# Moving the MLA query/key gains from GpSimd to VectorE, trimming the rope pass and its semaphore counts, and draining the first head's transposes earlier on ScalarE

A Trainium2 kernel in raw Bass, reviewed for correctness before it was run.

## The reference

~~~python
import math, functools
import jax, jax.numpy as jnp
from jax import lax
import numpy as np
D_MODEL = 1024
BATCH = 1
SEQ = 128
DEPTH = 2
DEC_BATCH = 1
DEC_SEQ = 512
PAST_LEN = 128
GRID_W = 64
H_A = 6
DA = 32
V_A = 2 * DA
W_B = 256
CONV_W = 3
H_C = 6
NOPE_C = 64
ROPE_C = 32
QK_C = NOPE_C + ROPE_C
V_C = 64
Q_RANK = 192
KV_RANK = 128
IN_COLS = 2 * H_A * 2 * DA + H_A * V_A + 3 * W_B + Q_RANK + KV_RANK + ROPE_C
MIX_W = H_A * V_A + W_B + H_C * V_C
D_FF = 2816
N_EXPERTS = 8
TOP_K = 2
MOE_FF = 1024
N_DENSE = (DEPTH + 1) // 2
N_MOE = DEPTH // 2
ROPE_THETA = 10000.0
Q_BLOCK = 128
EPS = 1e-6
F32 = jnp.float32
kernel_name = 'hybrid_diffattn_shortconv_mla_denoise_step'
def rmsnorm(x, g):
    xf = x.astype(F32)
    y = xf * lax.rsqrt(jnp.mean(xf * xf, axis=-1, keepdims=True) + EPS)
    return (y * g.astype(F32)).astype(x.dtype)
def split_in(proj):
    sizes = (H_A * 2 * DA, H_A * 2 * DA, H_A * V_A, W_B, W_B, W_B, Q_RANK, KV_RANK, ROPE_C)
    outs = []
    start = 0
    for s in sizes:
        outs.append(proj[..., start:start + s])
        start += s
    return outs
def grid_positions(T):
    t = jnp.arange(T, dtype=jnp.int32)
    return (t // GRID_W).astype(F32), (t % GRID_W).astype(F32)
def axial_rope(x, rows, cols):
    half = x.shape[-1] // 2
    n = half // 2
    inv = jnp.power(ROPE_THETA, -jnp.arange(n, dtype=F32) / n)
    shape = (rows.shape[0],) + (1,) * (x.ndim - 3) + (n,)
    def rot(xh, pos):
        ang = pos[:, None] * inv[None, :]
        cos = jnp.cos(ang).reshape(shape).astype(x.dtype)
        sin = jnp.sin(ang).reshape(shape).astype(x.dtype)
        x1, x2 = xh[..., :n], xh[..., n:]
        return jnp.concatenate([x1 * cos - x2 * sin, x1 * sin + x2 * cos], axis=-1)
    return jnp.concatenate([rot(x[..., :half], rows), rot(x[..., half:], cols)], axis=-1)
def rope_tail(x, rows, cols):
    return jnp.concatenate([x[..., :NOPE_C], axial_rope(x[..., NOPE_C:], rows, cols)], axis=-1)
def sweep_query_blocks(fn, q):
    B, T = q.shape[:2]
    nb = T // Q_BLOCK
    qb = jnp.moveaxis(q.reshape((B, nb, Q_BLOCK) + q.shape[2:]), 1, 0)
    out = jnp.moveaxis(lax.map(fn, qb), 0, 1)
    return out.reshape((B, T) + out.shape[3:])
def diff_attention(q, k, v, lam):
    scale = DA ** -0.5
    def block(qb):
        s = jnp.einsum('bqhcd,bkhcd->bhcqk', qb, k).astype(F32) * scale
        p = jax.nn.softmax(s, axis=-1)
        w = p[:, :, 0] - lam * p[:, :, 1]
        return jnp.einsum('bhqk,bkhe->bqhe', w.astype(v.dtype), v)
    return sweep_query_blocks(block, q)
def softmax_attention(q, k, v):
    scale = QK_C ** -0.5
    def block(qb):
        s = jnp.einsum('bqhd,bkhd->bhqk', qb, k).astype(F32) * scale
        p = jax.nn.softmax(s, axis=-1)
        return jnp.einsum('bhqk,bkhe->bqhe', p.astype(v.dtype), v)
    return sweep_query_blocks(block, q)
def conv3_centred(u, w, b):
    L = u.shape[-2]
    pad = [(0, 0)] * (u.ndim - 2) + [(1, 1), (0, 0)]
    up = jnp.pad(u, pad)
    return up[..., 0:L, :] * w[0] + up[..., 1:L + 1, :] * w[1] + up[..., 2:L + 2, :] * w[2] + b
def mla_keys(ckv_n, k_rope, w_kb, w_vb, knorm_c):
    B, S = ckv_n.shape[:2]
    k_nope = (ckv_n @ w_kb).reshape(B, S, H_C, NOPE_C)
    v = (ckv_n @ w_vb).reshape(B, S, H_C, V_C)
    k_r = jnp.broadcast_to(k_rope[:, :, None, :], (B, S, H_C, ROPE_C))
    k = rmsnorm(jnp.concatenate([k_nope, k_r], axis=-1), knorm_c)
    return k, v
def swiglu(x, wg, wu, wd):
    return (jax.nn.silu(x @ wg) * (x @ wu)) @ wd
def moe_ffn(x, router_w, wg, wu, wd):
    B, T, D = x.shape
    xt = x.reshape(B * T, D)
    logits = (xt @ router_w).astype(F32)
    topv, topi = lax.top_k(logits, TOP_K)
    gates = jax.nn.softmax(topv, axis=-1)
    combine = jnp.sum(jax.nn.one_hot(topi, N_EXPERTS, dtype=F32) * gates[..., None], axis=1).astype(x.dtype)
    out = jnp.zeros_like(xt)
    for e in range(N_EXPERTS):
        out = out + combine[:, e:e + 1] * swiglu(xt, wg[e], wu[e], wd[e])
    return out.reshape(B, T, D)
def token_mixer(h, lw, lam, l_init, ctx):
    B, T, _ = h.shape
    a_q, a_k, a_v, b_b, b_c, b_x, c_q, c_kv, c_kr = split_in(h @ lw['w_in'])
    q_a = rmsnorm(a_q.reshape(B, T, H_A, 2, DA), lw['qnorm_a'])
    k_a = rmsnorm(a_k.reshape(B, T, H_A, 2, DA), lw['knorm_a'])
    v_a = a_v.reshape(B, T, H_A, V_A)
    q_c = rmsnorm((rmsnorm(c_q, lw['norm_qa']) @ lw['w_qb']).reshape(B, T, H_C, QK_C), lw['qnorm_c'])
    ckv_n = rmsnorm(c_kv, lw['norm_kva'])
    k_c, v_c = mla_keys(ckv_n, c_kr, lw['w_kb'], lw['w_vb'], lw['knorm_c'])
    u = b_c * b_x
    if ctx is None:
        state = (k_a, v_a, ckv_n, c_kr)
        ka_all, va_all, kc_all, vc_all = k_a, v_a, k_c, v_c
        conv = conv3_centred(u, lw['conv_w'], lw['conv_b'])
    else:
        state = None
        rows, cols = grid_positions(T)
        q_a = axial_rope(q_a, rows, cols)
        k_a = axial_rope(k_a, rows, cols)
        q_c = rope_tail(q_c, rows, cols)
        k_c = rope_tail(k_c, rows, cols)
        ctx_k, ctx_v, ctx_ckv, ctx_kr = ctx
        kc_ctx, vc_ctx = mla_keys(ctx_ckv, ctx_kr, lw['w_kb'], lw['w_vb'], lw['knorm_c'])
        ka_all = jnp.concatenate([ctx_k, k_a], axis=1)
        va_all = jnp.concatenate([ctx_v, v_a], axis=1)
        kc_all = jnp.concatenate([kc_ctx, k_c], axis=1)
        vc_all = jnp.concatenate([vc_ctx, v_c], axis=1)
        rows_n = T // GRID_W
        conv = conv3_centred(u.reshape(B, rows_n, GRID_W, W_B), lw['conv_w'], lw['conv_b']).reshape(B, T, W_B)
    o_a = diff_attention(q_a, ka_all, va_all, lam)
    o_a = rmsnorm(o_a, lw['subln_a']) * (1.0 - l_init)
    o_c = softmax_attention(q_c, kc_all, vc_all)
    o_b = b_b * conv
    y = jnp.concatenate([o_a.reshape(B, T, H_A * V_A), o_b, o_c.reshape(B, T, H_C * V_C)], axis=-1) @ lw['w_out']
    return y, state
def trunk_layer(x, mod, lw, lam, l_init, ffn, ctx):
    shift1, scale1, gate1, shift2, scale2, gate2 = jnp.split(mod, 6, axis=-1)
    h = rmsnorm(x, lw['norm_mix']) * (1 + scale1) + shift1
    y, state = token_mixer(h, lw, lam, l_init, ctx)
    x = x + gate1 * y
    h = rmsnorm(x, lw['norm_ffn']) * (1 + scale2) + shift2
    x = x + gate2 * ffn(h)
    return x, state
def setup_inputs(seed: int = 0) -> dict:
    key = jax.random.key(seed)
    ks = iter(jax.random.split(key, 64))
    def nrm(shape, scale=1.0):
        return scale * jax.random.normal(next(ks), shape, jnp.float32)
    def gain(shape):
        return 1.0 + 0.05 * nrm(shape)
    s = D_MODEL ** -0.5
    return {
        'x_prompt': nrm((BATCH, SEQ, D_MODEL)),
        'x_sample': nrm((DEC_BATCH, DEC_SEQ, D_MODEL)),
        'cache_diff_k': nrm((DEC_BATCH, DEPTH, PAST_LEN, H_A, 2, DA)),
        'cache_diff_v': nrm((DEC_BATCH, DEPTH, PAST_LEN, H_A, V_A)),
        'cache_mla_ckv': nrm((DEC_BATCH, DEPTH, PAST_LEN, KV_RANK)),
        'cache_mla_krope': nrm((DEC_BATCH, DEPTH, PAST_LEN, ROPE_C)),
        'c': nrm((DEC_BATCH, D_MODEL)),
        'c_ctx': nrm((D_MODEL,)),
        'w_ada': nrm((DEPTH, D_MODEL, 6 * D_MODEL), 0.5 * s),
        'b_ada': nrm((DEPTH, 6 * D_MODEL), 0.02),
        'norm_mix': gain((DEPTH, D_MODEL)),
        'norm_ffn': gain((DEPTH, D_MODEL)),
        'w_in': nrm((DEPTH, D_MODEL, IN_COLS), s),
        'qnorm_a': gain((DEPTH, DA)),
        'knorm_a': gain((DEPTH, DA)),
        'lambda_q1': nrm((DEPTH, DA), 0.1),
        'lambda_k1': nrm((DEPTH, DA), 0.1),
        'lambda_q2': nrm((DEPTH, DA), 0.1),
        'lambda_k2': nrm((DEPTH, DA), 0.1),
        'subln_a': gain((DEPTH, V_A)),
        'conv_w': nrm((DEPTH, CONV_W, W_B), CONV_W ** -0.5),
        'conv_b': nrm((DEPTH, W_B), 0.02),
        'norm_qa': gain((DEPTH, Q_RANK)),
        'w_qb': nrm((DEPTH, Q_RANK, H_C * QK_C), Q_RANK ** -0.5),
        'norm_kva': gain((DEPTH, KV_RANK)),
        'w_kb': nrm((DEPTH, KV_RANK, H_C * NOPE_C), KV_RANK ** -0.5),
        'w_vb': nrm((DEPTH, KV_RANK, H_C * V_C), KV_RANK ** -0.5),
        'qnorm_c': gain((DEPTH, QK_C)),
        'knorm_c': gain((DEPTH, QK_C)),
        'w_out': nrm((DEPTH, MIX_W, D_MODEL), MIX_W ** -0.5),
        'ffn_w_gate': nrm((N_DENSE, D_MODEL, D_FF), s),
        'ffn_w_up': nrm((N_DENSE, D_MODEL, D_FF), s),
        'ffn_w_down': nrm((N_DENSE, D_FF, D_MODEL), D_FF ** -0.5),
        'router_w': nrm((N_MOE, D_MODEL, N_EXPERTS), s),
        'moe_w_gate': nrm((N_MOE, N_EXPERTS, D_MODEL, MOE_FF), s),
        'moe_w_up': nrm((N_MOE, N_EXPERTS, D_MODEL, MOE_FF), s),
        'moe_w_down': nrm((N_MOE, N_EXPERTS, MOE_FF, D_MODEL), MOE_FF ** -0.5),
    }
def reference(x_prompt, x_sample, cache_diff_k, cache_diff_v, cache_mla_ckv, cache_mla_krope, c, c_ctx,
              w_ada, b_ada, norm_mix, norm_ffn, w_in, qnorm_a, knorm_a, lambda_q1, lambda_k1, lambda_q2,
              lambda_k2, subln_a, conv_w, conv_b, norm_qa, w_qb, norm_kva, w_kb, w_vb, qnorm_c, knorm_c,
              w_out, ffn_w_gate, ffn_w_up, ffn_w_down, router_w, moe_w_gate, moe_w_up, moe_w_down):
    xp = x_prompt
    xs = x_sample
    st_k, st_v, st_ckv, st_kr = [], [], [], []
    for l in range(DEPTH):
        lw = {
            'w_in': w_in[l], 'w_out': w_out[l], 'norm_mix': norm_mix[l], 'norm_ffn': norm_ffn[l],
            'qnorm_a': qnorm_a[l], 'knorm_a': knorm_a[l], 'subln_a': subln_a[l],
            'conv_w': conv_w[l], 'conv_b': conv_b[l],
            'norm_qa': norm_qa[l], 'w_qb': w_qb[l], 'norm_kva': norm_kva[l],
            'w_kb': w_kb[l], 'w_vb': w_vb[l], 'qnorm_c': qnorm_c[l], 'knorm_c': knorm_c[l],
        }
        l_init = 0.8 - 0.6 * math.exp(-0.3 * l)
        lam = (jnp.exp(jnp.sum(lambda_q1[l].astype(F32) * lambda_k1[l].astype(F32)))
               - jnp.exp(jnp.sum(lambda_q2[l].astype(F32) * lambda_k2[l].astype(F32))) + l_init)
        i = l // 2
        if l % 2 == 0:
            ffn = functools.partial(swiglu, wg=ffn_w_gate[i], wu=ffn_w_up[i], wd=ffn_w_down[i])
        else:
            ffn = functools.partial(moe_ffn, router_w=router_w[i], wg=moe_w_gate[i], wu=moe_w_up[i], wd=moe_w_down[i])
        mod_ctx = (jax.nn.silu(c_ctx)[None, :] @ w_ada[l] + b_ada[l])[:, None, :]
        mod_lat = (jax.nn.silu(c) @ w_ada[l] + b_ada[l])[:, None, :]
        xp, st = trunk_layer(xp, mod_ctx, lw, lam, l_init, ffn, None)
        st_k.append(st[0])
        st_v.append(st[1])
        st_ckv.append(st[2])
        st_kr.append(st[3])
        ctx = (cache_diff_k[:, l], cache_diff_v[:, l], cache_mla_ckv[:, l], cache_mla_krope[:, l])
        xs, _ = trunk_layer(xs, mod_lat, lw, lam, l_init, ffn, ctx)
    new_diff_k = jnp.stack(st_k, axis=1)
    new_diff_v = jnp.stack(st_v, axis=1)
    new_mla_ckv = jnp.stack(st_ckv, axis=1)
    new_mla_krope = jnp.stack(st_kr, axis=1)
    return (xp, xs, new_diff_k, new_diff_v, new_mla_ckv, new_mla_krope)
_drawn_inputs = setup_inputs
def setup_inputs(seed=0):
    import zlib
    import numpy as np
    out = dict(_drawn_inputs(seed))
    spreads = {}
    factors = {'cache_mla_ckv': 4.728,
     'cache_mla_krope': 8.0,
     'qnorm_a': 8.0,
     'lambda_q1': 8.0,
     'lambda_k1': 7.572,
     'lambda_q2': 8.0,
     'lambda_k2': 5.39,
     'subln_a': 3.91,
     'conv_b': 8.0,
     'norm_qa': 8.0,
     'qnorm_c': 8.0,
     'knorm_c': 8.0}
    for name, (base, spread) in spreads.items():
        noise = np.random.default_rng([zlib.crc32(name.encode()), seed]).standard_normal(out[name].shape)
        drawn = base * np.exp(spread * noise) if base else spread * noise
        out[name] = __import__('jax').numpy.asarray(drawn.astype(out[name].dtype))
    for name, factor in factors.items():
        out[name] = (out[name] * factor).astype(out[name].dtype)
    return out
~~~

## The kernel before

This version passed the check below.

Parts that the change does not touch are left out, as marked.

~~~python
import math
from contextlib import ExitStack
import numpy as np
import concourse.bass as bass
from concourse import mybir
P = 128
D_MODEL, KC = 1024, 8
CTX, LAT = 128, 512
TOK = CTX + LAT
NT = TOK // P
HALF = TOK // 2
DEPTH = 2
HEADS = 6
DA, VA_W = 32, 64
NOPE, ROPE_W = 64, 32
QK = NOPE + ROPE_W
Q_RANK, KV_RANK = 192, 128
QR = Q_RANK // 2
A_W = HEADS * 2 * DA
W_B = 256
C_W = Q_RANK + KV_RANK + ROPE_W
IN_COLS = 3 * A_W + 3 * W_B + C_W
B_COL = 3 * A_W
C_COL = B_COL + 3 * W_B
PROJ = [(0, A_W), (A_W, A_W), (C_COL, C_W), (2 * A_W, A_W)]
D_FF, EXPERTS, MOE_FF = 2816, 8, 1024
GRID_W = 64
EPS = 1e-6
KEYS = 5 * P
KT_TILES = 6
RAW_SLOTS = 4
UNIT = 2048
ADA_COLS = 512
HEAD_COLS = 5 * D_MODEL
ADA_BLOCKS = HEAD_COLS // ADA_COLS
N_ADA = 2 * ADA_BLOCKS
MOD_HEAD = HEAD_COLS // P
N_DOTS = DEPTH * 48 - MOD_HEAD
DOT_BUFS = 3
U_CONV, U_QKV, U_LATENT, U_OUT, U_FFN = 0, 3, 11, 12, 16
ROUND = 12
DENSE_ROUNDS = 2
TAIL_FF = D_FF - DENSE_ROUNDS * MOE_FF
TAIL_PAIRS = TAIL_FF // 256
FFN_UNITS = [DENSE_ROUNDS * ROUND + 2 * TAIL_PAIRS + 4, 0]
LAYER_U = [0, U_FFN + FFN_UNITS[0]]
STRIP = 32
EARLY_BLOCKS = 2 * D_MODEL // ADA_COLS
LATE_BLOCKS = ADA_BLOCKS - EARLY_BLOCKS
A_RAW, LATE_RAW = 2 * EARLY_BLOCKS, 3
WINDOW = STRIP + 2 * (max(EARLY_BLOCKS, LATE_BLOCKS) - 1)
N_VEC = 74
SMALL_W = HEADS * QK * 2 + 2 * A_W
R_MIX, R_FFN, R_BADA, R_CW, R_CB, R_QA, N_ROWS = 0, 8, 16, 64, 70, 72, 74
G_QA, G_KA, G_SUB, G_KV, G_QC, G_KC, G_W = 0, 32, 64, 128, 256, 352, 448
M_SHIFT1, M_SCALE1, M_GATE1, M_SHIFT2, M_SCALE2, M_GATE2 = 0, 8, 16, 24, 32, 40
NORMS = 26
ITEMS = 2 * HEADS * NT
A_ITEMS = HEADS * NT
SCORES = 3 * HEADS * NT
TURNS = 9 * HEADS
K_SUM, K_ROOT, K_NORM, K_OUT = A_ITEMS + 4, A_ITEMS + 14, A_ITEMS + 16, ITEMS - NT - 1
TILE_ORDER = [1, 2, 3, 4, 0]
TOP_K = 2
X_CHUNKS = {1: 0, 2: 4 + 4 * DENSE_ROUNDS, 3: 8 + 4 * DENSE_ROUNDS}
MT = EXPERTS + (TOP_K * TOK - EXPERTS) // P
SLOTS = MT * P
M_RAW, M_SPLIT = 5, 4
# ... lines 69 to 73 left out
STAGES = stage_order()
FIRST_UNIT = {stage: 4 * i for i, stage in enumerate(STAGES)}
M_UNITS = 4 * len(STAGES)
# ... lines 77 to 88 left out
HT_AT, SILU_AT, AT_AT, OUT_AT = moe_events()
MUL_AT = {FIRST_UNIT["up", i] + 4: i for i in range(MT)}
def products_before(u, parity=None):
    n = 0
    for v in range(u):
        r = v - LAYER_U[v >= LAYER_U[1]]
        if (r < U_QKV or r >= U_OUT) and (parity is None or v % 2 == parity):
            n += 1
    return n
# ... lines 98 to 125 left out
def trunk_program(nc, I, O):
    f32, f32r = mybir.dt.float32, mybir.dt.float32r
    ALU, ACT, AX = mybir.AluOpType, mybir.ActivationFunctionType, mybir.AxisListType
    nc_base = (nc.sbuf_base + 31) // 32 * 32
    ctx = ExitStack()
    with ctx:
        def at(name, shape, offset, dt=f32):
            return nc.alloc_sbuf_tensor_at(name, shape, dt, offset=nc_base + offset)
        OFF_X, OFF_RAW, OFF_SPLIT, OFF_H = 0, 20480, 53248, 86016
        OFF_R = OFF_H + 40960
        OFF_QC, OFF_E, OFF_OB = OFF_R + 35328, OFF_R + 46848, OFF_R + 62208
        OFF_U = OFF_R + 67328
        OFF_CN = OFF_U + 3200
        OFF_S = OFF_R + 77568
# ... lines 140 to 142 left out
        H = at("H", [P, 2, KC, TOK], OFF_H, f32r)
        MIX = at("MIX", [P, 2, KC, TOK], OFF_H, f32r)
        VC = at("VC", [P, KT_TILES, A_W], OFF_H)
        PT = [at(f"PT{i}", [P, KEYS], OFF_H + 32256 + 2560 * i) for i in range(2)]
        KCn = at("KCn", [P, KT_TILES, HEADS, QK], OFF_H + 18432)
        OFF_CT = OFF_H + 32256
        CQT = [at(f"CQT{i}", [QR, 2, 2, P], OFF_CT + 3072 * i, f32r) for i in range(2)]
        CKT = [at(f"CKT{i}", [P, 2, P], OFF_CT + 3072 * i + 2048, f32r) for i in range(2)]
        rope_c = at("rope_c", [P, HEADS, ROPE_W], OFF_CT + 6144)
        QA = at("QA", [P, NT, A_W], OFF_R)
        KA = at("KA", [P, KT_TILES, A_W], OFF_R + 7680)
        VA = at("VA", [P, KT_TILES, A_W], OFF_R + 16896)
        rope_a = at("rope_a", [P, A_W], OFF_R + 26112)
        QC = at("QC", [P, NT, HEADS, QK], OFF_QC)
        OC = at("OC", [P, NT, HEADS * QK], OFF_QC)[:, :, 0:A_W]
        WL = at("WL", [P, 2, SMALL_W], OFF_E, f32r)
        E = at("E", [P, 3, 2, KEYS], OFF_E)
        CONV = at("CONV", [P, 2, TOK], OFF_OB)
        UU = at("UU", [P, 2, TOK], OFF_U)
# ... lines 162 to 164 left out
        CC = at("CC", [P, KV_RANK + ROPE_W], OFF_U + 2560)
        ROWS = [at("ROWS", [P, ADA_COLS], OFF_U)[:, :], raw[3][:, 0:ADA_COLS]]
        HM = at("HM", [P, 2, TOK], OFF_U + 5120)
        SQB = at("SQB", [P, NT, A_W], OFF_U)
        SSO, RTO, NTO = (at(n, [P, NT * HEADS], OFF_U + 7680 + 128 * i) for i, n in enumerate(("SSO", "RTO", "NTO")))
        CN = at("CN", [P, NT, C_W], OFF_CN)
        KS = at("KS", [P, KT_TILES, 2, 4, DA], OFF_H + 9216)
        QT = [at(f"QT{s}", [P, 2, TOK], OFF_SPLIT + s * 16384, f32r) for s in range(2)]
        KT = [at(f"KT{s}", [P, 2, KT_TILES * P], OFF_SPLIT + s * 16384 + 5120, f32r) for s in range(2)]
        QS = [at(f"QS{s}", [P, NT, 2, 4, DA], OFF_SPLIT + s * 16384 + 11264) for s in range(2)]
        LT = [at(f"LT{s}", [QK, (NT + KT_TILES) * P], OFF_SPLIT + s * 16384) for s in range(2)]
        ACTB = at("ACTB", [P, 2, KC, TOK], OFF_R, f32r)
        SG = at("SG", [P, 2, TOK], OFF_R + 61440)
        AT = at("AT", [P, 2, TOK], OFF_R + 66560)
        RW = at("RW", [P, KC * EXPERTS], OFF_R + 71680)
        RWS = at("RWS", [P, 2, KC * EXPERTS], OFF_R + 71936, f32r)
        LGT = at("LGT", [EXPERTS, TOK], OFF_R + 67328)
        LG = at("LG", [P, NT, EXPERTS], OFF_R + 72448)
        TOP = at("TOP", [P, NT, 8], OFF_R + 72608)
        IDX = at("IDX", [P, NT, 8], OFF_R + 72768, mybir.dt.uint32)
        IDXF = at("IDXF", [P, NT, 8], OFF_R + 72928)
        GT = at("GT", [P, NT, 4], OFF_R + 73088)
        CB = at("CB", [P, 2, NT, EXPERTS], OFF_R + 73184)
# ... lines 188 to 190 left out
        HT = [at(f"HT{i}", [P, 2, KC, P], 8192 * i, f32r) for i in range(2)]
        MSG = at("MSG", [P, MOE_FF], 16384)
        XTM = at("XTM", [P, NT, D_MODEL], OFF_R)
        HTM = at("HTM", [P, NT, D_MODEL], OFF_R + 20480)
        MACT = at("MACT", [P, MOE_FF], OFF_R + 20480)
        MAT = [at(f"MAT{i}", [P, 2, KC, P], OFF_R + 24576 + 8192 * i, f32r) for i in range(2)]
        GROW = at("GROW", [P, 2, D_MODEL], OFF_R + 40960)
        HIN = [at(f"HIN{i}", [P, D_MODEL], OFF_R + 49152 + 4096 * i) for i in range(2)]
        MOUT = [at(f"MOUT{i}", [P, D_MODEL], OFF_R + 57344 + 4096 * i) for i in range(2)]
        TRI, IDR = at("TRI", [P, P], OFF_R + 65536), at("IDR", [P, P], OFF_R + 66048, f32r)
        THR, TIO = at("THR", [P, EXPERTS, NT], OFF_R + 69888), at("TIO", [P, MT], OFF_R + 70048)
        MC = at("MC", [P, NT + 1, EXPERTS], OFF_R + 73504)
        MM = at("MM", [P, NT, EXPERTS], OFF_R + 73696)
        GE = at("GE", [P, EXPERTS, NT], OFF_R + 73856)
        NTL, CUM, BASE, ONE8 = (at(n, [P, EXPERTS], OFF_R + 74016 + 32 * i)
                                for i, n in enumerate(("NTL", "CUM", "BASE", "ONE8")))
        POS = at("POS", [P, NT, EXPERTS], OFF_R + 74144)
        PR = at("PR", [P, TOP_K, NT, EXPERTS], OFF_R + 74304)
        SL = at("SL", [P, TOP_K * NT], OFF_R + 74624)
        SLI = at("SLI", [P, TOP_K * NT], OFF_R + 74688, mybir.dt.uint32)
        ET, ETF = at("ET", [P, MT, EXPERTS], OFF_R + 74752), at("ETF", [P, MT], OFF_R + 75296)
        ETI = at("ETI", [P, MT], OFF_R + 75392, mybir.dt.int32)
        YLOW, YHIGH = at("YLOW", [P, NT, D_MODEL], OFF_X), at("YHIGH", [P, NT, D_MODEL], OFF_RAW)
        SLG = at("SLG", [P, TOP_K, NT], OFF_R + 75488, mybir.dt.uint32)
        LOWER = at("LOWER", [P, NT], OFF_R + 75552)
        GLH = at("GLH", [P, TOP_K, 2, NT], OFF_R + 75584)
        CROW = at("CROW", [P, 2, D_MODEL], OFF_R + 40960)
        DOTW = [at(f"DOTW{i}", [P, D_MODEL], OFF_R + 49152 + 4096 * i) for i in range(DOT_BUFS)]
        DOTS = at("DOTS", [P, D_MODEL], OFF_R + 71680)
        ZERO = at("ZERO", [P, D_MODEL // 4], OFF_R + 75776)
        HS = nc.dram_tensor("rows_of_slots", (SLOTS, D_MODEL), f32, kind="Internal").ap()
        YS = nc.dram_tensor("outs_of_slots", (SLOTS, D_MODEL), f32, kind="Internal").ap()
        LB = at("LB", [P, DEPTH, 4, DA], OFF_R + 35328)
        araw = raw + [at(f"araw{i}", [P, UNIT], OFF_R + UNIT * 4 * (i - RAW_SLOTS)) for i in range(RAW_SLOTS, A_RAW)]
        XSQ = at("XSQ", [P, KC, TOK], OFF_R + 36864)
        XACC = at("XACC", [P, TOK], OFF_U)
# ... lines 227 to 232 left out
        MOD = small("MOD", DEPTH * 48 * 2)[:, :].rearrange("p (l m v) -> p l m v", l=DEPTH, v=2)
        GS = small("GS", DEPTH * 2 * KC * 2)[:, :].rearrange("p (l n k v) -> p l n k v", l=DEPTH, n=2, v=2)
        VEC = small("VEC", DEPTH * N_ROWS)[:, :].rearrange("p (l r) -> p l r", l=DEPTH)
        ROPE = small("ROPE", 4 * 64)[:, :].rearrange("p (t s d) -> p t s d", t=4, s=2)
        GR = small("GR", DEPTH * G_W)[:, :].rearrange("p (l g) -> p l g", l=DEPTH)
        CSIL = small("CSIL", 2 * KC)[:, :].rearrange("p (v k) -> p k v", v=2)
        COND = [at("COND", [P, KC, WINDOW], OFF_R + 62464)[:, :, :],
                raw[3][:, ADA_COLS:ADA_COLS + KC * WINDOW].rearrange("p (k n) -> p k n", k=KC)]
        SEL = small("SEL", 2 * LATE_BLOCKS)
        LAM, LTMP = small("LAM", DEPTH), small("LTMP", DEPTH * 2)
        SS, SSC = small("SS", 24), small("SSC", 4)
        RT, RTC = small("RT", 24), small("RTC", 4)
        NT_ = small("NT_", 24)
        NM, SM, RC, CNEG = small("NM", 6), small("SM", 6), small("RC", 6), small("CNEG", 3)
        iota8, eps = small("iota8", 8), small("eps", 1)
        XMEAN, XROOT, XTMP = small("XMEAN", NT), small("XROOT", NT), small("XTMP", NT)
        XWARM = small("XWARM", 1)
        assert nc_base + s_off[0] <= nc.sbuf_usable_end, (nc_base + s_off[0], nc.sbuf_usable_end)
        PS = ctx.enter_context(nc.psum_tensor("PS", [P, 8, 512], f32))
        PSF = PS[:, :, :].rearrange("p b n -> p (b n)")
        XSUM = PS[:, 0, HALF:HALF + NT]
        XRSTD = [PS[:, 4, 0:CTX], PS[:, 5, 0:LAT]]
# ... lines 255 to 266 left out
        S = {n: ctx.enter_context(nc.semaphore(n)) for n in names}
        ada_in = [ctx.enter_context(nc.semaphore(f"ada_in{i}")) for i in range(A_RAW)]
        late_in = [ctx.enter_context(nc.semaphore(f"late_in{i}")) for i in range(LATE_RAW)]
        raw_ready = [ctx.enter_context(nc.semaphore(f"raw_ready{i}")) for i in range(RAW_SLOTS)]
        piece_ready = [ctx.enter_context(nc.semaphore(f"piece_ready{i}")) for i in range(M_RAW)]
        dot_in = [ctx.enter_context(nc.semaphore(f"dot_in{i}")) for i in range(DOT_BUFS)]
        rows_in = [ctx.enter_context(nc.semaphore(f"rows_in{i}")) for i in range(2)]
        outs_stored = [ctx.enter_context(nc.semaphore(f"outs_stored{i}")) for i in range(2)]
        y_low_in = [ctx.enter_context(nc.semaphore(f"y_low_in{i}")) for i in range(NT)]
        y_in = [ctx.enter_context(nc.semaphore(f"y_in{i}")) for i in range(NT)]
# ... lines 277 to 285 left out
        V_RANGES = [(0, 0, CTX), (1, CTX, TOK)]
        HALVES = [[(0, 0, CTX), (1, CTX, HALF)], [(1, 0, HALF)]]
# ... lines 288 to 293 left out
        def _(sp):
# ... lines 295 to 313 left out
            for l in range(DEPTH):
# ... lines 315 to 358 left out
                for j in range(tail):
                    for i, name in enumerate(("ffn_w_gate", "ffn_w_up")):
                        c = first + j * 256
                        load(n + 2 * j + i, chunks(I[name][0])[:, :, c:c + 256], KC, 256)
# ... lines 363 to 366 left out
            sp.wait_ge(S["split_lo"], LAYER_U[1] + U_FFN)
            for i, (kind, tile) in enumerate(STAGES):
                owner = sp.value_load(ETI[0:1, tile:tile + 1], min_val=0, max_val=EXPERTS - 1)
                for j in range(4):
# ... lines 371 to 382 left out
            sp.wait_ge(S["y_out"], 16 * NT)
        @block.gpsimd
        def _(pool):
            ch = Chain(pool, S["pool"])
            nc.gpsimd.memset(ones[:, :], 1.0).then_inc(S["const_ready"], 1)
            ch.then(nc.gpsimd.memset(ident[:, :], 0.0))
            nc.gpsimd.affine_select(out=ident[:, :], in_=ident[:, :], compare_op=ALU.not_equal, fill=1.0, base=0,
                                    pattern=[[-1, P]], channel_multiplier=1).then_inc(S["const_ready"], 1)
            nc.gpsimd.memset(eps[:, :], EPS).then_inc(S["eps_ready"], 1)
            for e in range(8):
                nc.gpsimd.memset(iota8[:, e:e + 1], float(e)).then_inc(S["iota_ready"], 1)
            pool.dma_start(LB[:, :, :, :].rearrange("p l i d -> p (l i d)"),
                           I["lambdas"].broadcast_to([P, DEPTH * 4 * DA])).then_inc(S["lam_in"], 16)
            pool.dma_start(GR.rearrange("p l g -> p (l g)"), I["gains"].broadcast_to([P, DEPTH * G_W])).then_inc(
                S["lam_in"], 16)
            pool.dma_start(ROPE[:, :, :, :], I["rope"].rearrange("p (t s d) -> p t s d", t=4, s=2)).then_inc(
                S["lam_in"], 16)
            def gain_rope(l, buf, t, groups, d, col, scratch, rotate):
                x = buf
                gain = GR[:, l, col:col + d].unsqueeze(1).broadcast_to([P, groups, d])
                ins = nc.gpsimd.tensor_tensor(x, x, gain, ALU.mult)
                if not rotate:
                    ins.then_inc(S["roped"], 1)
                    return
                ch.then(ins)
                tail = x[:, :, d - ROPE_W:d]
                pairs = tail.rearrange("p g (h s n) -> p g h s n", h=2, s=2)
                out = scratch.rearrange("p g (h s n) -> p g h s n", h=2, s=2)
                cos, sin = ROPE[:, t - 1, 0, :], ROPE[:, t - 1, 1, :].rearrange("p (h s n) -> p h s n", h=2, s=2)
                for s in range(2):
                    ins = nc.gpsimd.tensor_tensor(
                        out[:, :, :, s, :], pairs[:, :, :, 1 - s, :],
                        sin[:, :, s, :].unsqueeze(1).broadcast_to([P, groups, 2, 8]), ALU.mult)
                ch.then(ins)
                ch.then(nc.gpsimd.tensor_tensor(tail, tail, cos.unsqueeze(1).broadcast_to([P, groups, ROPE_W]),
                                                ALU.mult))
                nc.gpsimd.tensor_tensor(tail, tail, scratch, ALU.add).then_inc(S["roped"], 1)
            pool.wait_ge(S["setup_done"], 1)
            pool.wait_ge(S["iota_ready"], 8)
            stores = 0
            for l in range(DEPTH):
                for m in range(2 * NT):
                    g, t = m // NT, m % NT
                    buf = QA if g == 0 else KA
                    pool.wait_ge(S["normed"], l * 21 + m + 1)
                    gain_rope(l, buf[:, t, :].rearrange("p (g d) -> p g d", d=DA), t, 2 * HEADS, DA,
                              (G_QA, G_KA)[g], rope_a[:, :].rearrange("p (g d) -> p g d", d=DA), t > 0)
                    if g == 1 and t == 0:
                        pool.wait_ge(S["roped"], l * 21 + NT + 1)
                        pool.dma_start(O["new_diff_k"][0, l].rearrange("s h c d -> s (h c d)"),
                                       KA[:, 0, :]).then_inc(S["stores"], 16)
                        stores += 16
                pool.wait_ge(S["proj_free"], l * 20 + 3 * NT + 1)
                pool.dma_start(O["new_diff_v"][0, l].rearrange("s h e -> s (h e)"), VA[:, 0, :]).then_inc(S["stores"], 16)
                stores += 16
# ... lines 438 to 441 left out
                def stack(h):
                    if h:
                        pool.wait_ge(S["turned"], l * TURNS + 6 * h)
                    for buf, stack_, hi, lo in ((QA, QS[h % 2], (0, 2), (1, 3)), (KA, KS, (0, 1), (2, 3))):
                        src = buf[:, :, h * 2 * DA:(h + 1) * 2 * DA].rearrange("p t (c d) -> p t c d", c=2)
                        nc.gpsimd.tensor_copy(stack_[:, :, :, hi[1], :].bitcast(f32r), src)
                        ch.then(nc.gpsimd.tensor_copy(stack_[:, :, :, hi[0], :].bitcast(f32r), src))
                        for row in lo:
                            ins = nc.gpsimd.tensor_tensor(stack_[:, :, :, row, :].bitcast(f32r), src,
                                                          stack_[:, :, :, 0, :], ALU.subtract)
                    ins.then_inc(S["stacked"], 1)
                pool.wait_ge(S["roped"], l * 21 + 2 * NT)
                pool.wait_ge(S["cache_loaded"], (l + 1) * 64)
                pool.wait_ge(S["unit_used"], LAYER_U[l] + U_LATENT)
                stack(0)
                tiles = [(i % 2, i // 2) for i in range(2 * NT)] + [(1, NT)]
                for i, (k, t) in enumerate(tiles):
                    pool.wait_ge(S["normed"], l * 21 + 2 * NT + i + 1)
                    gain_rope(l, KCn[:, t, :, :] if k else QC[:, t, :, :], t, HEADS, QK, G_KC if k else G_QC,
                              rope_c[:, :, :], 0 < t < 5)
                pool.wait_ge(S["stores"], stores)
                for h in range(1, HEADS):
                    stack(h)
                pool.wait_ge(S["o_stored"], l * ITEMS + A_ITEMS)
                for t in range(NT):
                    nc.gpsimd.tensor_tensor(SQB[:, t, :], QA[:, t, :], QA[:, t, :], ALU.mult).then_inc(S["subln_sq"], 1)
                for t in range(NT):
                    pool.wait_ge(S["subln_done"], l * NT + t + 1)
                    v = QA[:, t, :].rearrange("p (h e) -> p h e", e=VA_W)
                    gain = GR[:, l, G_SUB:G_SUB + VA_W].unsqueeze(1).broadcast_to([P, HEADS, VA_W])
                    nc.gpsimd.tensor_tensor(v, v, gain, ALU.mult).then_inc(S["subln_gained"], 1)
                if l == 0:
                    pool.wait_ge(S["mix_lo"], 10)
                    for v, name in enumerate(("c_ctx", "c")):
                        src = I[name].unsqueeze(0) if v == 0 else I[name]
                        pool.dma_start(CROW[:, v, :], src.broadcast_to([P, D_MODEL])).then_inc(S["crow_in"], 16)
                    pool.wait_ge(S["h_lo"], 2 * KC)
                    ch.then(nc.gpsimd.memset(ZERO[:, :], 0.0))
                    for n in range(N_DOTS):
                        if n >= DOT_BUFS:
                            pool.wait_ge(S["dot_used"], n - DOT_BUFS + 1)
                        pool.dma_start(DOTW[n % DOT_BUFS][:, :], I["w_ada_rows"][n]).then_inc(dot_in[n % DOT_BUFS], 16)
                        if n % 3 == 2 and n // 3 < MT:
                            i = n // 3
                            pool.dma_start(HS[i * P:(i + 1) * P, :].rearrange("p (a n) -> p a n", a=4),
                                           ZERO[:, :].unsqueeze(1).broadcast_to([P, 4, D_MODEL // 4])).then_inc(
                                S["zeroed"], 16)
            pool.wait_ge(S["stores"], stores)
            pool.wait_ge(S["mix_lo"], 20)
            pool.wait_ge(S["conv_lo"], 2)
            ch.then(nc.gpsimd.memset(TRI[:, :], 0.0))
            nc.gpsimd.affine_select(out=TRI[:, :], in_=TRI[:, :], compare_op=ALU.is_ge, fill=1.0, base=0,
                                    pattern=[[-1, P]], channel_multiplier=1).then_inc(S["tables_ready"], 1)
            for j in range(NT):
                ins = nc.gpsimd.memset(THR[:, :, j:j + 1], float(j * P))
            for i in range(MT):
                ins = nc.gpsimd.memset(TIO[:, i:i + 1], float(i))
            ins.then_inc(S["tables_ready"], 1)
            pool.wait_ge(S["slots_ready"], 1)
# ... lines 501 to 518 left out
        N_ROW_LOADS = 3
# ... lines 520 to 525 left out
        def mixer_act(A, act, l, base, split_hi, squares, nsq, root, unit_squares, rows_out):
# ... lines 527 to 540 left out
            for g in range(4):
                split_hi(base + U_QKV + 2 * g + 2)
                for t in range(NT):
# ... lines 544 to 550 left out
                    if g < 2:
# ... lines 552 to 554 left out
                        if t:
                            root(2 * HEADS, DA)
                if g < 2:
                    root(2 * HEADS, DA)
                if g < 3:
                    split_hi(base + U_QKV + 2 * g + 3)
# ... lines 561 to 576 left out
            def turned_hi(t):
# ... lines 578 to 583 left out
                A.copy(CKT[t % 2][:, 0, :], bank[:, 2 * P:3 * P]).then_inc(S["ct_hi"], 1)
            def turn_out(h, g):
                act.wait_ge(S["turned"], l * TURNS + groups_before(h) + g + 1)
                s = h % 2
# ... lines 588 to 592 left out
                n = min(512, end - first)
                A.copy(dst[:, first:first + n], PS[0:dst.shape[0], 1 if h else 7, 0:n]).then_inc(S["turn_out"], 1)
            turned_hi(0)
            for t in range(KT_TILES):
                if t + 1 < KT_TILES:
                    turned_hi(t + 1)
                if t:
                    root(2 * HEADS, QK)
                act.wait_ge(S["lat_ready"], l * KT_TILES + t + 1)
                if t < NT:
                    A.copy(QC[:, t, :, :].rearrange("p h d -> p (h d)").rearrange("p (a n) -> p a n", a=2),
                           PS[:, 2:4, 0:288]).then_inc(S["lat_q"], 1)
                rope = CN[:, t, Q_RANK + KV_RANK:C_W] if t < NT else CC[:, KV_RANK:]
                A.copy(KCn[:, t, :, NOPE:QK], rope.unsqueeze(1).broadcast_to([P, HEADS, ROPE_W]))
                A.copy(KCn[:, t, :, 0:NOPE], PS[:, 4, 0:A_W].rearrange("p (h d) -> p h d", h=HEADS))
                A.copy(VC[:, t, :], PS[:, 5, 0:A_W]).then_inc(S["lat_k"], 1)
                used = nsq[0]
                if t < NT:
                    act.wait_ge(S["lat_q"], l * NT + t + 1)
                    squares(QC[:, t, :, :], HEADS * QK, HEADS).then_inc(S["nsq_ready"], 1)
                act.wait_ge(S["lat_k"], l * KT_TILES + t + 1)
                act.wait_ge(S["nsq_used"], used)
                A.activation(sqk[:, :].rearrange("p (g d) -> p g d", g=HEADS), KCn[:, t, :, :], ACT.Square).then_inc(
                    S["nsq_ready"], 1)
                nsq[0] += 2 if t < NT else 1
                if t:
                    turn_out(0, t - 1)
            turn_out(0, KT_TILES - 1)
            root(HEADS, QK)
            if l == 0:
                rows_out(1)
            for k in range(-2, ITEMS):
                if k + 2 < ITEMS:
                    j = k + 2
                    cols = KEYS if TILE_ORDER[j % NT] else P
                    for c in range(comps_of(j)):
# ... lines 629 to 636 left out
                        A.activation(out, src, ACT.Exp, bias=NM[:, m:m + 1], accum_out=SM[:, m:m + 1]).then_inc(
                            S["exp_ready"], 1)
                if (hg := groups_at(k, 0)) is not None:
                    turn_out(*hg)
                if k >= 0:
                    cols = KEYS if TILE_ORDER[k % NT] else P
                    act.wait_ge(S["pt_ready"], l * ITEMS + k + 1)
                    A.copy(PT[k % 2][:, 0:cols], PSF[:, 3072:3072 + cols]).then_inc(S["pt_out"], 1)
                if (hg := groups_at(k, 1)) is not None:
                    turn_out(*hg)
                if k == K_ROOT:
                    act.wait_ge(S["subln_sum"], l + 1)
# ... lines 649 to 771 left out
        def _(act):
            A = nc.scalar
# ... lines 774 to 826 left out
            def root(g, d):
                m = nroot[0] % 2
                act.wait_ge(S["nsq_used"], root_at[nroot[0]])
                sums = SS[:, 12 * m:12 * m + g]
                A.activation(RT[:, 12 * m:12 * m + g], sums, ACT.Sqrt).then_inc(S["root_ready"], 1)
                nroot[0] += 1
            for l in range(DEPTH):
# ... lines 834 to 855 left out
        def mixer_dve(V, dve, ch, l, base, split_lo, sums, finish, refine, nsq, nroot, condition, modulation_out, gain):
            for g in range(4):
                split_lo(base + U_QKV + 2 * g + 2)
                if g < 2:
                    for t in range(NT + 1):
                        n = l * 21 + g * NT
                        if t < NT:
                            sums(2 * HEADS, DA, (S["normed"], n + t - 1) if g * NT + t > 1 else None)
                        if t:
                            finish((QA, KA)[g][:, t - 1, :].rearrange("p (g d) -> p g d", d=DA)).then_inc(
                                S["normed"], 1)
                if g < 3:
                    split_lo(base + U_QKV + 2 * g + 3)
                if g == 2:
                    for t in range(NT):
# ... lines 871 to 876 left out
                        kv = CN[:, t, Q_RANK:Q_RANK + KV_RANK]
                        V.scalar_tensor_tensor(out=kv, in0=kv, scalar=r[:, 1:2], in1=GR[:, l, G_KV:G_KV + KV_RANK],
                                               op0=ALU.mult, op1=ALU.mult).then_inc(S["nsq_used"], 1)
            def turned_lo(t):
# ... lines 881 to 889 left out
            def latents_sums(t):
                m, w = t % 2, 2 * HEADS if t < NT else HEADS
                if t > 1:
                    dve.wait_ge(S["normed"], l * 21 + 2 * NT + 2 * t - 2)
                for i, sq in enumerate((sqn, sqk) if t < NT else (sqk,)):
                    nsq[0] += 1
                    dve.wait_ge(S["nsq_ready"], nsq[0])
                    ins = V.tensor_reduce(SS[:, 12 * m + HEADS * i:12 * m + HEADS * (i + 1)],
                                          sq[:, 0:HEADS * QK].rearrange("p (g d) -> p g d", g=HEADS), op=ALU.add, axis=AX.X)
                ch.then(ins)
                s_ = SS[:, 12 * m:12 * m + w]
                V.tensor_scalar(s_, s_, 1.0 / QK, EPS, ALU.mult, ALU.add).then_inc(S["nsq_used"], w // HEADS)
            def latents_finish(t):
                m, w = t % 2, 2 * HEADS if t < NT else HEADS
                nroot[1] += 1
                dve.wait_ge(S["root_ready"], nroot[1])
                r = RT[:, 12 * m:12 * m + w]
                refine(r, r, SS[:, 12 * m:12 * m + w], NT_[:, 12 * m:12 * m + w])
                for i, x in enumerate((QC, KCn) if t < NT else (KCn,)):
                    r = RT[:, 12 * m + HEADS * i:12 * m + HEADS * (i + 1)]
                    V.tensor_tensor(x[:, t, :, :], x[:, t, :, :], r.unsqueeze(2).broadcast_to([P, HEADS, QK]),
                                    ALU.mult).then_inc(S["normed"], 1)
            if l == 0:
                condition(1)
            turned_lo(0)
            for t in range(KT_TILES):
                if t + 1 < KT_TILES:
                    turned_lo(t + 1)
# ... lines 918 to 921 left out
            for k in range(-2, ITEMS + 1):
# ... lines 923 to 948 left out
                if k >= 1:
# ... lines 950 to 954 left out
                    V.tensor_scalar(dst, PS[:, 0, 0:VA_W], RC[:, m:m + 1], None, ALU.mult).then_inc(S["o_stored"], 1)
                if 0 <= k - K_SUM < 2 * NT and (k - K_SUM) % 2 == 0:
                    t = (k - K_SUM) // 2
                    dve.wait_ge(S["subln_sq"], l * NT + t + 1)
# ... lines 959 to 1131 left out
        def _(dve):
            V = nc.vector
# ... lines 1134 to 1173 left out
            def modulation_out(i):
# ... lines 1175 to 1177 left out
                V.tensor_tensor(MOD[:, 0, m:m + 4 * n, :].rearrange("p (b c) v -> p c b v", c=4),
                                PS[:, 7, 0:8 * n].rearrange("p (c b v) -> p c b v", c=4, v=2),
                                bias.unsqueeze(3).broadcast_to([P, 4, n, 2]), ALU.add).then_inc(S["ada_out"], 1)
                dve.wait_ge(S["ada_out"], i + 1)
            def gain(l, norm):
                m, first = ((M_SCALE1, R_MIX), (M_SCALE2, R_FFN))[norm]
                ch.then(V.tensor_scalar(GS[:, l, norm, :, :], MOD[:, l, m:m + KC, :], 1.0, None, ALU.add))
# ... lines 1185 to 1353 left out
        def mixer_pe(T, pe, l, base, turn, product, h_ready, late_unit, rows_turn):
# ... lines 1355 to 1360 left out
            for g in range(4):
                w_ = PROJ[g][1]
                for half in range(2):
                    u = base + U_QKV + 2 * g + half
                    pe.wait_ge(S["split_lo"], u + 1)
                    W = split[u % 2][:, :, 0:4 * w_].rearrange("p s (k n) -> p s k n", k=4)
# ... lines 1367 to 1394 left out
            def turn_group(h, g):
                n = l * TURNS + groups_before(h) + g
                if h or g:
                    pe.wait_ge(S["turn_out"], n)
                if h < HEADS:
                    stack, tiles, first = (QS[h % 2], NT, 4 * g) if g < 3 else (KS, KT_TILES, 4 * (g - 3))
# ... lines 1401 to 1409 left out
            for t in range(KT_TILES):
# ... lines 1411 to 1422 left out
                if t < NT:
                    for hf in range(2):
                        for j in range(2):
                            for a, w in passes:
                                T.matmul(PS[:, 2 + hf, 0:288], CQT[t % 2][:, a, j, :],
                                         WL[0:QR, w, j * qw + hf * 288:j * qw + (hf + 1) * 288],
                                         start=(j == 0 and a == 0 and w == 0), stop=(j == 1 and w == 1))
                for i in range(2):
                    for a, w in passes:
                        ins = T.matmul(PS[:, 4 + i, 0:A_W], CKT[t % 2][:, a, :],
                                       WL[:, w, 2 * qw + i * A_W:2 * qw + (i + 1) * A_W],
                                       start=(a == 0 and w == 0), stop=(w == 1))
                ins.then_inc(S["lat_ready"], 1)
            pe.wait_ge(S["lat_ready"], (l + 1) * KT_TILES)
            pe.sem_inc(S["unit_used"], 1)
            def score(j, c):
                h, t, n = j // NT, TILE_ORDER[j % NT], score_of(j, c)
                s = h % 2
                if n >= 2:
                    pe.wait_ge(S["exp_ready"], l * SCORES + n - 1)
                if j % NT == 0 and c == 0:
                    pe.wait_ge(S["turn_out"], l * TURNS + groups_before(h + 1))
                width = HALF if t else P
                for hf in range(2 if t else 1):
# ... lines 1447 to 1455 left out
            if l == 0:
                pe.wait_ge(S["turn_out"], KT_TILES)
                rows_turn(1)
            for k in range(-2, ITEMS + 1):
                if k + 2 < ITEMS:
                    for c in range(comps_of(k + 2)):
                        score(k + 2, c)
                if (hg := groups_at(k, 0)) is not None:
                    if hg == (HEADS, 0):
                        pe.wait_ge(S["roped"], (l + 1) * 21)
                    if hg[0] < HEADS and hg[1] == 0:
                        pe.wait_ge(S["stacked"], l * HEADS + hg[0] + 1)
                    turn_group(*hg)
                if k >= 1:
                    j = k - 1
                    h, t = j // NT, TILE_ORDER[j % NT]
                    pe.wait_ge(S["pt_out"], l * ITEMS + j + 1)
                    if j:
                        pe.wait_ge(S["o_stored"], l * ITEMS + j)
                    tiles = range(1, 6) if t else range(1)
                    V, col = (VA, h * VA_W) if h < HEADS else (VC, (h - HEADS) * VA_W)
                    for i, kt in enumerate(tiles):
                        ins = T.matmul(PS[:, 0, 0:VA_W], PT[j % 2][:, i * P:(i + 1) * P], V[:, kt, col:col + VA_W],
                                       start=(i == 0), stop=(i == len(tiles) - 1))
                    ins.then_inc(S["o_ready"], 1)
                if 0 <= k < ITEMS:
# ... lines 1482 to 1489 left out
                    ins.then_inc(S["pt_ready"], 1)
                if (hg := groups_at(k, 1)) is not None:
                    turn_group(*hg)
            pe.wait_ge(S["o_stored"], (l + 1) * 60)
# ... lines 1494 to 1510 left out
        def moe_pe(T, pe, turn, h_ready):
            pe.wait_ge(S["router_lo"], 1)
            for k in range(KC):
                h_ready(k)
                for a, w in ((0, 0), (1, 0), (0, 1)):
                    for hf in range(2):
                        ins = T.matmul(PS[0:EXPERTS, 2 + hf, 0:HALF], RWS[:, w, k * EXPERTS:(k + 1) * EXPERTS],
                                       H[:, a, k, hf * HALF:(hf + 1) * HALF], start=(k == 0 and a == 0 and w == 0),
                                       stop=(k == KC - 1 and w == 1))
            ins.then_inc(S["logits_ready"], 1)
# ... lines 1521 to 1580 left out
            def piece(n):
# ... lines 1582 to 1596 left out
                W, A = msplit[n % M_SPLIT], (MAT if kind == "down" else HT)[tile % 2]
# ... lines 1598 to 1629 left out
        def _(pe):
            T = nc.tensor
# ... lines 1632 to 1639 left out
            def product(u, k_chunks, A, r=None, ready=None):
                pe.wait_ge(S["split_lo"], u + 1 + (0 if r is None else r * ROUND))
                W = split[u % 2][:, :, 0:k_chunks * 256].rearrange("p s (k n) -> p s k n", k=k_chunks)
# ... lines 1643 to 1653 left out
            def modulate(i, j, n, W):
                b, last = j // 2, n // 2 - 1
                first = 2 * (last - b)
                W = W[:, :].rearrange("p (k n) -> p k n", k=KC // 2)
# ... lines 1658 to 1705 left out
_INPUTS = ["x_prompt", "x_sample", "cache_diff_k", "cache_diff_v", "cache_mla_ckv", "cache_mla_krope", "c", "c_ctx",
# ... lines 1707 to 1710 left out
_OUTPUTS = [("y_prompt", (1, CTX, D_MODEL)), ("y_sample", (1, LAT, D_MODEL)),
# ... lines 1712 to 1745 left out
def kernel(**inputs):
# ... lines 1747 to 1750 left out
    for name, a in laid_out(inputs).items():
        a = np.ascontiguousarray(a)
        arrays["in_" + name] = a
        I[name] = nc.dram_tensor("in_" + name, a.shape, mybir.dt.from_np(a.dtype), kind="ExternalInput").ap()
    table = rope_table()
    arrays["in_rope"] = table
    I["rope"] = nc.dram_tensor("in_rope", table.shape, mybir.dt.float32, kind="ExternalInput").ap()
    for name, shape in _OUTPUTS:
        O[name] = nc.dram_tensor("out_" + name, shape, mybir.dt.float32, kind="ExternalOutput").ap()
# ... lines 1760 to 1763 left out
~~~

## The change

The MLA norm gains are folded into the VectorE normalisation as one `scalar_tensor_tensor` per head, so GpSimd only rotates the four latent-token tiles of `QC` and `KCn`. `gain_rope` is split into `gained` and `rope`, and the `roped` count per layer becomes `ROPED`. PE additionally waits on `normed`, because the unrotated tiles no longer pass through GpSimd. ScalarE drains head 0's transpose groups before it waits for the next latent product, so the transpose bank is freed sooner.

~~~diff
--- before.py
+++ after.py
@@ -54,8 +54,9 @@
 R_MIX, R_FFN, R_BADA, R_CW, R_CB, R_QA, N_ROWS = 0, 8, 16, 64, 70, 72, 74
 G_QA, G_KA, G_SUB, G_KV, G_QC, G_KC, G_W = 0, 32, 64, 128, 256, 352, 448
 M_SHIFT1, M_SCALE1, M_GATE1, M_SHIFT2, M_SCALE2, M_GATE2 = 0, 8, 16, 24, 32, 40
 NORMS = 26
+ROPED = 4 * NT - 2
 ITEMS = 2 * HEADS * NT
 A_ITEMS = HEADS * NT
 SCORES = 3 * HEADS * NT
 TURNS = 9 * HEADS
@@ -396,16 +397,12 @@
             pool.dma_start(GR.rearrange("p l g -> p (l g)"), I["gains"].broadcast_to([P, DEPTH * G_W])).then_inc(
                 S["lam_in"], 16)
             pool.dma_start(ROPE[:, :, :, :], I["rope"].rearrange("p (t s d) -> p t s d", t=4, s=2)).then_inc(
                 S["lam_in"], 16)
-            def gain_rope(l, buf, t, groups, d, col, scratch, rotate):
-                x = buf
-                gain = GR[:, l, col:col + d].unsqueeze(1).broadcast_to([P, groups, d])
-                ins = nc.gpsimd.tensor_tensor(x, x, gain, ALU.mult)
-                if not rotate:
-                    ins.then_inc(S["roped"], 1)
-                    return
-                ch.then(ins)
+            def gained(l, x, groups, d, col):
+                g = GR[:, l, col:col + d].unsqueeze(1).broadcast_to([P, groups, d])
+                return nc.gpsimd.tensor_tensor(x, x, g, ALU.mult)
+            def rope(x, t, groups, d, scratch):
                 tail = x[:, :, d - ROPE_W:d]
                 pairs = tail.rearrange("p g (h s n) -> p g h s n", h=2, s=2)
                 out = scratch.rearrange("p g (h s n) -> p g h s n", h=2, s=2)
                 cos, sin = ROPE[:, t - 1, 0, :], ROPE[:, t - 1, 1, :].rearrange("p (h s n) -> p h s n", h=2, s=2)
@@ -424,12 +421,17 @@
                 for m in range(2 * NT):
                     g, t = m // NT, m % NT
                     buf = QA if g == 0 else KA
                     pool.wait_ge(S["normed"], l * 21 + m + 1)
-                    gain_rope(l, buf[:, t, :].rearrange("p (g d) -> p g d", d=DA), t, 2 * HEADS, DA,
-                              (G_QA, G_KA)[g], rope_a[:, :].rearrange("p (g d) -> p g d", d=DA), t > 0)
+                    x = buf[:, t, :].rearrange("p (g d) -> p g d", d=DA)
+                    ins = gained(l, x, 2 * HEADS, DA, (G_QA, G_KA)[g])
+                    if t:
+                        ch.then(ins)
+                        rope(x, t, 2 * HEADS, DA, rope_a[:, :].rearrange("p (g d) -> p g d", d=DA))
+                    else:
+                        ins.then_inc(S["roped"], 1)
                     if g == 1 and t == 0:
-                        pool.wait_ge(S["roped"], l * 21 + NT + 1)
+                        pool.wait_ge(S["roped"], l * ROPED + NT + 1)
                         pool.dma_start(O["new_diff_k"][0, l].rearrange("s h c d -> s (h c d)"),
                                        KA[:, 0, :]).then_inc(S["stores"], 16)
                         stores += 16
                 pool.wait_ge(S["proj_free"], l * 20 + 3 * NT + 1)
@@ -449,17 +451,16 @@
                         for row in lo:
                             ins = nc.gpsimd.tensor_tensor(stack_[:, :, :, row, :].bitcast(f32r), src,
                                                           stack_[:, :, :, 0, :], ALU.subtract)
                     ins.then_inc(S["stacked"], 1)
-                pool.wait_ge(S["roped"], l * 21 + 2 * NT)
+                pool.wait_ge(S["roped"], l * ROPED + 2 * NT)
                 pool.wait_ge(S["cache_loaded"], (l + 1) * 64)
                 pool.wait_ge(S["unit_used"], LAYER_U[l] + U_LATENT)
                 stack(0)
-                tiles = [(i % 2, i // 2) for i in range(2 * NT)] + [(1, NT)]
-                for i, (k, t) in enumerate(tiles):
-                    pool.wait_ge(S["normed"], l * 21 + 2 * NT + i + 1)
-                    gain_rope(l, KCn[:, t, :, :] if k else QC[:, t, :, :], t, HEADS, QK, G_KC if k else G_QC,
-                              rope_c[:, :, :], 0 < t < 5)
+                for t in range(1, NT):
+                    for k, buf in enumerate((QC, KCn)):
+                        pool.wait_ge(S["normed"], l * 21 + 2 * NT + 2 * t + k + 1)
+                        rope(buf[:, t, :, :], t, HEADS, QK, rope_c[:, :, :])
                 pool.wait_ge(S["stores"], stores)
                 for h in range(1, HEADS):
                     stack(h)
                 pool.wait_ge(S["o_stored"], l * ITEMS + A_ITEMS)
@@ -597,8 +598,9 @@
                 if t + 1 < KT_TILES:
                     turned_hi(t + 1)
                 if t:
                     root(2 * HEADS, QK)
+                    turn_out(0, t - 1)
                 act.wait_ge(S["lat_ready"], l * KT_TILES + t + 1)
                 if t < NT:
                     A.copy(QC[:, t, :, :].rearrange("p h d -> p (h d)").rearrange("p (a n) -> p a n", a=2),
                            PS[:, 2:4, 0:288]).then_inc(S["lat_q"], 1)
@@ -614,10 +616,8 @@
                 act.wait_ge(S["nsq_used"], used)
                 A.activation(sqk[:, :].rearrange("p (g d) -> p g d", g=HEADS), KCn[:, t, :, :], ACT.Square).then_inc(
                     S["nsq_ready"], 1)
                 nsq[0] += 2 if t < NT else 1
-                if t:
-                    turn_out(0, t - 1)
             turn_out(0, KT_TILES - 1)
             root(HEADS, QK)
             if l == 0:
                 rows_out(1)
@@ -905,11 +905,14 @@
                 dve.wait_ge(S["root_ready"], nroot[1])
                 r = RT[:, 12 * m:12 * m + w]
                 refine(r, r, SS[:, 12 * m:12 * m + w], NT_[:, 12 * m:12 * m + w])
                 for i, x in enumerate((QC, KCn) if t < NT else (KCn,)):
-                    r = RT[:, 12 * m + HEADS * i:12 * m + HEADS * (i + 1)]
-                    V.tensor_tensor(x[:, t, :, :], x[:, t, :, :], r.unsqueeze(2).broadcast_to([P, HEADS, QK]),
-                                    ALU.mult).then_inc(S["normed"], 1)
+                    gains = GR[:, l, G_QC:G_QC + QK] if t < NT and i == 0 else GR[:, l, G_KC:G_KC + QK]
+                    for h in range(HEADS):
+                        c = 12 * m + HEADS * i + h
+                        ins = V.scalar_tensor_tensor(out=x[:, t, h, :], in0=x[:, t, h, :], scalar=RT[:, c:c + 1], in1=gains,
+                                                     op0=ALU.mult, op1=ALU.mult)
+                    ins.then_inc(S["normed"], 1)
             if l == 0:
                 condition(1)
             turned_lo(0)
             for t in range(KT_TILES):
@@ -1461,9 +1464,10 @@
                     for c in range(comps_of(k + 2)):
                         score(k + 2, c)
                 if (hg := groups_at(k, 0)) is not None:
                     if hg == (HEADS, 0):
-                        pe.wait_ge(S["roped"], (l + 1) * 21)
+                        pe.wait_ge(S["roped"], (l + 1) * ROPED)
+                        pe.wait_ge(S["normed"], (l + 1) * 21)
                     if hg[0] < HEADS and hg[1] == 0:
                         pe.wait_ge(S["stacked"], l * HEADS + hg[0] + 1)
                     turn_group(*hg)
                 if k >= 1:
~~~

## The check

The check is the build for the chip, then a run in the instruction-level simulator with its race detector on. The run must end, and the outputs must be finite and agree with the reference within bounds. The ways it can end:

A. it passes
B. a data race: two accesses to the same memory (SBUF, PSUM or DRAM) that nothing orders, a PSUM bank conflict among them
C. a semaphore race: a wait that different increments can meet, or an increment or clear that is not ordered with a wait and can change what the wait sees
D. deadlock or hang: instructions wait on each other for ever, whether the build finds the cycle, the simulator stops, or the run times out
E. NaN or inf turns up in an output or on the way
F. wrong values: finite, but they differ from the reference by more than the check allows
G. a read of memory that was never written or still holds another tile's data, or an access out of bounds
H. the build refuses the kernel: no space, an operand or instruction that the hardware rules do not allow, or a check of the builder such as low-precision accumulation
I. the chip stops the program with an error

## The review, before the run

**`roped` counts.** The first GpSimd loop gives one increment per trip for 2·NT = 10 trips, from `gained` at t = 0 and from `rope` otherwise. The latent loop gives 4 tiles × 2 buffers = 8. The sum of 18 equals `ROPED = 4 * NT - 2`. In layer 0 the waits are 6, 10 and 18; in layer 1 they are 24, 28 and 36. Each is reachable at its place. All three visible `l * 21` waits on `roped` were converted.

**`normed` counts.** Each layer has 10 increments from QA/KA, then 2 per tile for t < 5, then 1 for t = 5, which is still 21. Only the last of six per-head operations increments. GpSimd waits `l * 21 + 2 * NT + 2 * t + k + 1`. For t = 1 that is 13 for QC and 14 for KCn, matching the order in `latents_finish`. The slot guard in `latents_sums`, `2 * NT + 2 * t - 2`, still means that tile t−2 is finished. Incrementing only on the last operation relies on in-order completion, as the passing code already does in `stack` and in the two `tensor_reduce` calls.

**QC and KCn into PE.** Tiles 0 and 5 now skip GpSimd, so 18 on `roped` proves only `normed` 20. The added `pe.wait_ge(S["normed"], (l + 1) * 21)` covers KCn tile 5. Rotated tiles are covered by `roped`. `OC` overwrites QC only after PE has passed these waits.

**Operands and numerics.** `x[:, t, h, :]` and `gains` are both [P, 96], and the scalar is the [P, 1] column `12 * m + HEADS * i + h`. The form already runs for `kv`. The order (x·r)·g is unchanged, and rope still follows the gain. Tile 5 takes `G_KC` because `t < NT` is false. VectorE already reads `GR` earlier in the same layer, so the table is loaded. All operands start at partition 0.

**ScalarE reordering.** `turn_out(0, t - 1)` now precedes `act.wait_ge(S["lat_ready"], ...)`. In the old order that drain followed latent product t. A PE that turned group t before product t would therefore have deadlocked, because `turn_group` waits for the previous `turn_out`. The natural reading is that PE turns group t−1 before product t. That turn needs only `turn_out(0, t - 2)`, from the previous ScalarE trip, so the early drain cannot block itself. If PE lagged by another trip, a `lat_k` wait ahead of the turn could close a cycle; those PE lines are not shown. Bank 7 remains guarded by `turned` and `turn_out`.

**Scratch `rope_c`: least trusted.** Previously every rotation was preceded by a gain and `ch.then(ins)`. That wait also separated the last `tensor_tensor(tail, tail, scratch, ALU.add)` from the next write of the scratch. In the latent loop, the next trip now waits only on VectorE's `normed` before the sine product overwrites `rope_c`. This is a write after a read on one engine, with only program order between them.

Each GpSimd core serves its own partitions and takes instructions in order, so the read precedes the write. The Trainium skill's GPSIMD Engine Reference warns of reads of another core's writes, which is not this case. A detector that wants a semaphore even here would report it. The old `ch.then` between the sine products and the cosine product guards only this kind of hazard, which is some evidence for caution. Reads of freshly written scratch and tail are still chained inside `rope`.

**Aliasing.** `rope_c` starts at OFF_H + 38400. The second `PT` ends at OFF_H + 37376 and the `CQT`/`CKT` pairs end at OFF_H + 38400, so neither overlaps `rope_c`. Head 0's QT/KT writes still follow `stacked`, which follows `unit_used`.

**Names.** `rope` inside `mixer_act` is a local of another function and does not collide with the new helper.

The counts close, and the remaining doubt is the program-order scratch reuse.

A 0.66, B 0.19, C 0.02, D 0.07, E 0.01, F 0.02, G 0.01, H 0.01, I 0.01

Forecast: A

## The result

The version failed with a data race.

~~~text
RaceCondition: Single-core race (core 0)
WRITE(rope_c_66) without proper synchronization with prior op READ(rope_c_66) which is Pool instruction #78, but this WRITE is only synchronized with Pool instructions through #77.
Prior Instruction I-2639 :  PL TensorTensor wait:S[pool]>=29 out=[dt.float32@QC_71_set+640:[[2880, 128], [96, 6], [1, 32]]] in=[dt.float32@QC_71_set+640:[[2880, 128], [96, 6], [1, 32]], dt.float32@rope_c_66_set:[[192, 128], [1, 192]]] op=AluOpType.add  update:S[roped]++1
Current Instruction I-2641 :  PL TensorTensor wait:S[normed]>=14 out=[dt.float32@rope_c_66_set:[[192, 128], [16, 12], [1, 8]]] in=[dt.float32@KCn_61_set+648:[[3456, 128], [96, 6], [16, 2], [1, 8]], dt.float32@ROPE_166_set+32:[[256, 128], [0, 6], [16, 2], [1, 8]]] op=AluOpType.mult 
~~~

## The repair

A later version passed the same check. Against the failing version:

~~~diff
--- before.py
+++ after.py
@@ -453,18 +453,19 @@
                                                           stack_[:, :, :, 0, :], ALU.subtract)
                     ins.then_inc(S["stacked"], 1)
                 pool.wait_ge(S["roped"], l * ROPED + 2 * NT)
                 pool.wait_ge(S["cache_loaded"], (l + 1) * 64)
                 pool.wait_ge(S["unit_used"], LAYER_U[l] + U_LATENT)
                 stack(0)
                 for t in range(1, NT):
                     for k, buf in enumerate((QC, KCn)):
                         pool.wait_ge(S["normed"], l * 21 + 2 * NT + 2 * t + k + 1)
+                        pool.wait_ge(S["roped"], l * ROPED + 2 * NT + 2 * t - 2 + k)
                         rope(buf[:, t, :, :], t, HEADS, QK, rope_c[:, :, :])
                 pool.wait_ge(S["stores"], stores)
                 for h in range(1, HEADS):
                     stack(h)
                 pool.wait_ge(S["o_stored"], l * ITEMS + A_ITEMS)
                 for t in range(NT):
                     nc.gpsimd.tensor_tensor(SQB[:, t, :], QA[:, t, :], QA[:, t, :], ALU.mult).then_inc(S["subln_sq"], 1)
                 for t in range(NT):
                     pool.wait_ge(S["subln_done"], l * NT + t + 1)
~~~

## Why

**The fault.** `rope_c` is a single scratch tile that every rotation in the latent loop shares. `rope` fills it with two sine products. Its last instruction, `nc.gpsimd.tensor_tensor(tail, tail, scratch, ALU.add).then_inc(S["roped"], 1)`, reads it. The next rotation's first instruction overwrites it. In the failing version nothing waits for that add before the overwrite.

**What the change removed.** Each latent trip of the old `gain_rope` began with a gain product that does not touch the scratch. When it rotated, `ch.then(ins)` followed. Waiting for that later Pool instruction also put the previous trip's add behind the wait. The change moved the latent gains to VectorE, so both the product and its chain left the loop. What remains before `rope(buf[:, t, :, :], t, HEADS, QK, rope_c[:, :, :])` is one wait on `normed`, which VectorE raises.

**The trips in the message.** A row of `QC` is 5 × 576 = 2880 elements, and 640 = 576 + 64 is the tail of tile 1. The prior instruction is therefore the final add for t = 1, k = 0. `KCn` offset 648 is 640 + 8, the swapped half that the s = 0 sine product reads. In layer 0, `normed` ≥ 14 is 10 + 2 + 1 + 1, so the current instruction belongs to t = 1, k = 1. These two rotations are the first neighbours in the loop.

**Why the tool says #77.** The add waits on `S[pool]>=29`, raised by the chained instruction before it. By the order of the code that is the cosine product, so Pool is known to be finished through it. The add is #78. Its own increment goes to `roped`, which nobody on Pool waits for at this point. VectorE's `normed` 14 does not depend on the add either. That #77 is the cosine product is read from code order, since the body of `Chain` is not printed.

**The repair.** One line does the work: `pool.wait_ge(S["roped"], l * ROPED + 2 * NT + 2 * t - 2 + k)`. Before trip (t, k), the layer has made 2·NT increments in the first loop and 2(t − 1) + k in this one. The wait therefore asks for exactly the previous rotation's add. For t = 1, k = 1 in layer 0 the value is 11, the add the tool named. For t = 1, k = 0 the value is 10, which the earlier `roped` wait already required. The awaited add precedes each wait in Pool's own order, so the line cannot block itself.

This supplies the missing order; it does not hide the access. By the same reasoning two alternating scratch tiles would also be ordered, because the chained waits inside the trip between come after the add in question (not run).

**What has nothing to do with it.** The repair leaves alone the per-head `scalar_tensor_tensor`, the earlier `turn_out`, the new `ROPED` count and PE's added `normed` wait. All of them are in the version that passed. The first GpSimd loop keeps its gain product and `ch.then(ins)` before every rotation, so `rope_a` stayed ordered.

**Not settled.** The tool message shows one report. By reading, the same gap stands between all eight rotations of each layer, seven places per layer (not run).

## On a chip

Probably only the checker objects. The Trainium skill's GPSIMD Engine Reference says that each core serves its own 16 partitions of every instruction and starts the next one once its share is finished, and its stale-data warning concerns bytes that a different core wrote; here both instructions use the same partitions of `rope_c`. That is reasoning from the page, and no chip run is shown.

## The review in hindsight

The review named the right buffer, the right pair of instructions and the lost `ch.then(ins)`, marked it as the least trusted place, and then forecast A with B at 0.19. The step that went wrong is resting the forecast on this sentence, which may well be true of the chip: "Each GpSimd core serves its own partitions and takes instructions in order, so the read precedes the write."

That argues about the hardware, while the question was whether the race detector accepts program order within one engine. That was judged likely without looking for a same-engine write after read in the passing kernel that went without a wait.

The code pointed the other way. In `rope`, the wait between the sine products and the cosine product protects only an in-place overwrite of `tail` that the sine products read. The scratch reads are already covered by the chain after the cosine product. The review noticed this and called it "some evidence for caution", but gave it too little weight. With only `normed` left before the scratch write, and `normed` independent of the add, there was no semaphore path from reader to writer.

The rest of the review held: the `roped` and `normed` counts, the ScalarE reordering and the per-head operands all survive unchanged in the version that passed.

## What to carry to other kernels

When an instruction and its wait are moved to another engine, list every pair that the wait used to order, including reuse of a scratch buffer that the moved instruction never touched. For a shared scratch tile, trace a semaphore path from the last reader of one trip to the first writer of the next, even when both run on the same engine. This race detector did not accept Pool program order for a write after a read, so an argument about in-order hardware does not close such a doubt for the check.
